# A change to a kernel

A Trainium2 kernel in Tile. Each change is traced through the code before it is run; then its result is given, and at the end why.

## The inputs

From the reference program:

~~~python
D_MODEL = 1024
BATCH = 1
SEQ = 256
DEPTH = 1
GRID_W = 64
CTX_LEN = 256
HEAD_DIM = 64
ATT_HEADS = 8
ATT_KV_HEADS = 2
ATT_GROUPS = ATT_HEADS // ATT_KV_HEADS
ATT_DIM = ATT_HEADS * HEAD_DIM
KV_DIM = ATT_KV_HEADS * HEAD_DIM
WINDOW = 128
BLOCK = 128
ROPE_BASE = 10000.0
ATT_SCALE = HEAD_DIM ** -0.5
NEG_INF = -1e30
RWKV_HEADS = 8
RWKV_DIM = RWKV_HEADS * HEAD_DIM
DECAY_LORA = 64
ICL_LORA = 64
GATE_LORA = 128
GN_EPS = 64e-5
N_EXPERTS = 32
TOP_K = 4
D_EXPERT = D_MODEL
SWIGLU_LIMIT = 7.0
SWIGLU_ALPHA = 1.702
MOE_BLOCK = 128
RMS_EPS = 1e-6
ATT_COLS = ATT_DIM + 2 * KV_DIM
RWKV_SIZES = (RWKV_DIM, RWKV_DIM, RWKV_DIM, DECAY_LORA, DECAY_LORA, ICL_LORA, ICL_LORA, GATE_LORA)
RWKV_COLS = sum(RWKV_SIZES)
RWKV_OFFSETS = tuple(int(o) for o in np.cumsum(RWKV_SIZES)[:-1])
GATE_COLS = 2 * D_MODEL
PROJ_COLS = ATT_COLS + RWKV_COLS + GATE_COLS
F32 = jnp.float32
kernel_name = 'hybrid_gqa_rwkv7_moe_diffusion_layer'
~~~

The reference program's inputs, by name, type and shape:

~~~text
x: float32 [1, 256, 1024]
c: float32 [1, 1024]
ctx: float32 [1, 256, 1024]
c_ctx: float32 [1024]
w_ada: float32 [1, 1024, 6144]
b_ada: float32 [1, 6144]
g_pre_mix: float32 [1, 1024]
g_post_mix: float32 [1, 1024]
g_pre_ffn: float32 [1, 1024]
g_post_ffn: float32 [1, 1024]
w_in: float32 [1, 1024, 4736]
b_in: float32 [1, 4736]
mu_prev: float32 [1, 1920]
mu_next: float32 [1, 1920]
att_sinks: float32 [1, 8]
w0_f: float32 [1, 512]
w0_b: float32 [1, 512]
w2_f: float32 [1, 64, 512]
w2_b: float32 [1, 64, 512]
a0_f: float32 [1, 512]
a0_b: float32 [1, 512]
a2_f: float32 [1, 64, 512]
a2_b: float32 [1, 64, 512]
g2: float32 [1, 128, 512]
k_k: float32 [1, 512]
k_a: float32 [1, 512]
r_k: float32 [1, 8, 64]
ln_x_w: float32 [1, 512]
ln_x_b: float32 [1, 512]
w_up_att: float32 [1, 512, 1024]
w_up_rwkv: float32 [1, 512, 1024]
w_out: float32 [1, 1024, 1024]
w_router: float32 [1, 1024, 32]
b_router: float32 [1, 32]
w_gate_up: float32 [1, 32, 1024, 2048]
b_gate_up: float32 [1, 32, 2048]
w_down: float32 [1, 32, 1024, 1024]
b_down: float32 [1, 32, 1024]
~~~

## The kernel

This version passes the check below. Parts that the changes do not touch are left out, as marked.

~~~python
import math
from contextlib import ExitStack
import concourse.bass as bass
import concourse.tile as tile
from concourse import mybir
from concourse._compat import with_exitstack
F32 = mybir.dt.float32
F32R = mybir.dt.float32r
I32 = mybir.dt.int32
AF = mybir.ActivationFunctionType
ALU = mybir.AluOpType
PSUM = bass.MemoryType.PSUM
AX = mybir.AxisListType
D = 1024
T = 256
NE = 32
HD = 64
ATT_SCALE = HD ** -0.5
GN_EPS = 64e-5
RMS_EPS = 1e-6
LIMIT = 7.0
ALPHA = 1.702
EH = math.exp(-0.5)
SLOT = 64
VAT = 12
K0, WL, AL, V0, KA, VA, R0, GL, Q0, G0 = 0, 4, 5, 6, 10, 11, 12, 16, 17, 21
NT_IN = 37
ENG = ("PE", "DVE", "Activation", "Pool")
FILL = dict(k0=2.91, k1=2.86, k=1.75, f0=5.3, f1=5.0, i0=0.7, j=0.5, j1=2.88, c1=2.0, c2=2.04, c3=2.4, d1=1.5, d2=2.58, c4=2.1, g=4.49)
_PC = {}
def _layout():
    o = 0
    for name, n in (("c", 16), ("bada", 16), ("gpre", 8), ("rb", 17), ("mup", 17), ("mun", 17),
                    ("qb", 4), ("kb", 2), ("w0", 8), ("a0", 8), ("kk", 4), ("ka", 4), ("rk", 4),
                    ("lnw", 4), ("lnb", 4), ("gb", 16)):
        _PC[name] = (o, n)
        o += n
    return o
NPC = _layout()
CO = {}
def _clayout():
    o = 0
    for name, n in (("bones", 128), ("cen", 128), ("rot", 128), ("cos", 256), ("sin", 256),
                    ("am0", 128), ("am1", 128), ("sm0", 128), ("sm1", 128), ("scan", 256), ("hb", 128)):
        CO[name] = (o, n)
        o += n
    o = 2048
    for name, n in (("ident", 128), ("one", 2), ("sel", 2), ("tri", 128)):
        CO[name] = (o, n)
        o += n
    return o
NCO = _clayout()
@with_exitstack
def kernel_body(ctx: ExitStack, tc: tile.TileContext, A, out, dbg=None, stop=None):
    nc = tc.nc
    PE, V, S, G = nc.tensor, nc.vector, nc.scalar, nc.gpsimd
    dma = nc.sync.dma_start
    def mm(o, lhsT, rhs, start=True, stop=True):
        PE.matmul(o, lhsT, rhs, start=start, stop=stop)
    def show(name, ap):
        if dbg is not None and name in dbg:
            dma(dbg[name], ap)
    psum = ctx.enter_context(tc.tile_pool(name="psum", bufs=1, space=PSUM))
    heap = ctx.enter_context(tc.tile_pool(name="heap", bufs=1))
    work = ctx.enter_context(tc.tile_pool(name="work", bufs=1))
    keep = ctx.enter_context(tc.tile_pool(name="keep", bufs=1))
    dram = ctx.enter_context(tc.tile_pool(name="dram", bufs=1, space=bass.MemoryType.DRAM))
    banks = {"pm": 4, "pf": 2, "pa": 2}
    works = {"wz": 4, "we": 5}
    def view(t, shape, p0=0):
        n = 1
        for d in shape[1:]:
            n *= d
        v = t[p0:p0 + shape[0], 0:n]
        if len(shape) == 3:
            v = v.rearrange("p (a b) -> p a b", b=shape[2])
        elif len(shape) == 4:
            v = v.rearrange("p (a b c) -> p a b c", b=shape[2], c=shape[3])
        return v
    def bank(tag, shape=(128, 512)):
        return view(psum.tile([128, 512], F32, tag=tag, name=tag, bufs=banks[tag]), shape)
    def U(slot, name, shape=(128, 2048)):
        return view(heap.tile([128, 2048], F32, tag="u" + slot, name=name), shape)
    def W(tag, name, shape):
        return view(work.tile([128, 520], F32, tag=tag, name=name, bufs=works[tag]), shape)
    def small(name, n, bufs=2):
        return work.tile([128, n], F32, tag=name, name=name, bufs=bufs)
    def split_hi(eng, hi, src):
        if eng is S:
            S.activation(hi.bitcast(F32R), src, AF.Copy)
        else:
            eng.tensor_copy(hi.bitcast(F32R), src)
    def split_lo(eng, lo, src, hi):
        eng.tensor_tensor(lo.bitcast(F32R), src, hi, op=ALU.subtract)
    def mm3(o, lhsT, rhs, start=True, stop=True):
        (ah, al_), (bh, bl) = ([t.bitcast(F32R) for t in q] for q in (lhsT, rhs))
        mm(o, ah, bl, start, False)
        mm(o, ah, bh, False, False)
        mm(o, al_, bh, False, stop)
    cst2 = keep.tile([128, 132], F32, name="cst2")
    pc = keep.tile([128, NPC], F32, name="pc")
    dma(pc, A["pcol"])
    dma(cst2, A["cst"][:, 2048:2180])
    xin = []
# ... lines 105 to 117 left out
    def C(name, a=0, b=None):
        o, n = CO[name]
        t = cst
        if o >= 2048:
            t, o = cst2, o - 2048
        return t[:, o + a:o + (n if b is None else b)]
    def P(name, i=0, n=None):
        o, m = _PC[name]
        return pc[:, o + i:o + i + (1 if n is None else n)]
    ident = C("ident")
    silu = keep.tile([128, 8, 2], F32, name="silu")
    cT = keep.tile([128, 8, 32], F32, name="cT")
# ... lines 130 to 132 left out
    V.tensor_scalar(silu, silu, 1.0, 0.5, op0=ALU.add, op1=ALU.mult)
    S.activation(small("ss", 2, 4)[:, 0:1], silu[:, 0, 0:1], AF.Sqrt)
    V.tensor_tensor(cT[:, :, 0:2], silu, cv, op=ALU.mult)
    def rms_scale(src, slot):
        junk = U(slot, "junk", (128, D))
        ss = small("ss", 2, 4)[:, 0:1]
        S.activation(junk, src, AF.Square, accum_out=ss)
        V.tensor_scalar(ss, ss, 1.0 / D, RMS_EPS, op0=ALU.mult, op1=ALU.add)
        S.activation(ss, ss, AF.Sqrt)
        V.reciprocal(ss, ss)
        return ss
    def mean_scale(ss):
        V.tensor_tensor(ss[:, 0:1], ss[:, 0:1], ss[:, 1:2], op=ALU.add)
        V.tensor_scalar(ss[:, 0:1], ss[:, 0:1], 1.0 / D, RMS_EPS, op0=ALU.mult, op1=ALU.add)
        S.activation(ss[:, 0:1], ss[:, 0:1], AF.Sqrt)
        V.reciprocal(ss[:, 0:1], ss[:, 0:1])
    hraw = [U(f"j{r}", "hraw", (128, 8, 256)) for r in range(2)]
    hT = [[U(f"h{2 * r + q}", f"h{r}{q}", (128, 8, 256)) for q in range(2)] for r in range(2)]
    region = ExitStack()
    region.enter_context(tc.manual_schedule(engines={mybir.EngineType.PE}))
    for i in range(4):
        rs = rms_scale(xin[i], "a5")
        V.tensor_scalar(xin[i], xin[i], rs, None, op0=ALU.mult)
# ... lines 156 to 158 left out
    def transposes(ks):
        for k in ks:
            tp = bank("pm", (128, 4, 128))
            for i in range(4):
                PE.transpose(tp[:, i, :], xin[i][:, k * 128:(k + 1) * 128], ident)
            tpv = tp.rearrange("p (r a) b -> p r (a b)", r=2)
            for r in (1, 0):
                if k % 2:
                    S.activation(hraw[r][:, k], tpv[:, r], AF.Copy)
                else:
                    V.tensor_copy(hraw[r][:, k], tpv[:, r])
    mod = keep.tile([128, 2, 8, 2], F32, name="mod")
    def modulation(q):
# ... lines 172 to 183 left out
        ba = P("bada", 0, 16).rearrange("p (j k) -> p j k", j=2)[:, :, ks]
        V.tensor_tensor(mod[:, :, ks], mtp, ba.unsqueeze(3).to_broadcast([128, 2, 2, 2]), op=ALU.add)
        gb = P("gpre", 2 * q, 2).unsqueeze(2).to_broadcast([128, 2, 2])
        V.scalar_tensor_tensor(mod[:, 1, ks], mod[:, 1, ks], 1.0, gb, op0=ALU.add, op1=ALU.mult)
        for k in range(2 * q, 2 * q + 2):
# ... lines 189 to 198 left out
    win = {}
    raws = [U(n, "raw", (128, 2, 1024)) for n in ("x0", "x1", "t0")]
    def prep(ti):
        if ti in win or ti >= NT_IN:
            return
        n = len(win)
        raw = raws[min(n // 2, 2)][:, n % 2]
        dma(raw, A["win"][ti])
        slot = ("w0", "w1", "a6", "a2", "q0", "a5", "x1")[n] if n < 7 else ("w0", "w1")[(n - 7) % 2]
        t = U(slot, "win", (128, 2, 1024))
        split_hi(S, t[:, 0], raw)
        split_lo((G, G, V, V, G, V)[n] if n < 6 else (G, V)[n % 2], t[:, 1], raw, t[:, 0])
        win[ti] = [t[:, q].rearrange("p (k c) -> p k c", c=128) for q in range(2)]
    def proj(ti, n, ps, ks):
        prep(ti)
        for k in ks:
            for r in range(n // 256):
                mm3(ps[:, r * 256:r * 256 + 256], [w[:, k] for w in win[ti]], [h[:, k] for h in hT[r]],
                    k == 0 and r == 0, k == 7 and r == n // 256 - 1)
        if 7 in ks:
            for t in range(ti + 1, ti + 4):
                if ti > 5:
                    prep(t)
    streams = []
    debt = [0.0]
    def fill(us):
        debt[0] = max(debt[0], 0.0) + us if debt[0] > 0 else debt[0] + us
        while debt[0] > 0 and streams:
            try:
                debt[0] -= next(streams[0])
            except StopIteration:
                streams.pop(0)
    def proj_g(ti, n, out, tag="pf"):
        ps = bank(tag, (128, n))
        step = 1024 // n
        for k in range(0, 8, step):
            proj(ti, n, ps, range(k, k + step))
            yield 1.35
        out.append(ps)
# ... lines 238 to 257 left out
    dpc = keep.tile([128, 66], F32, name="dpc")
# ... lines 259 to 269 left out
    hgb = keep.tile([128, 16], F32, name="hgb")
    V.tensor_scalar(hgb, P("gb", 0, 16), 0.5, None, op0=ALU.mult)
    sinks = keep.tile([128, 8], F32, name="sinks")
    dma(sinks, A["sinks"].partition_broadcast(128))
    def shifted_g(ti, n, dst):
        o = []
        yield from proj_g(ti, n, o)
        shifted(ti, n, dst, o[0])
    def shifted(ti, n, dst, ps):
        ns = n // 256
        zp = W("wz", "zp", (128, 2, 258))
        G.memset(zp[:, 0:ns, 0:258:257], 0.0)
        u = W("wz", "zu", (128, 512))
        psv = ps.rearrange("p (s t) -> p s t", t=256)
        uv = u[:, 0:n].rearrange("p (s t) -> p s t", t=256)
        S.activation(zp[:, 0:ns, 1:257], psv, AF.Identity, bias=P("rb", ti))
        S.activation(uv, psv, AF.Identity, bias=bc0[:, ti:ti + 1], scale=c0[:, ti:ti + 1])
        V.scalar_tensor_tensor(uv, zp[:, 0:ns, 0:256], P("mup", ti), uv, op0=ALU.mult, op1=ALU.add)
        V.scalar_tensor_tensor(dst.rearrange("p (s t) -> p s t", t=256), zp[:, 0:ns, 2:258], P("mun", ti), uv,
                               op0=ALU.mult, op1=ALU.add)
    dr_mod = dram.tile([4, 1024], F32, name="drmod")
    ada = {}
    def ada_tile(b, k, slot):
# ... lines 293 to 306 left out
        if k < 7:
            return
        mbg = [W("wz", "mbg", (128, 512)) for _ in range(2)]
        for i in range(2):
            dma(mbg[i], A["mrow"][b, i])
        ps = acc
# ... lines 313 to 316 left out
        V.tensor_tensor(mbg[0], ps, mbg[0], op=ALU.add)
        V.scalar_tensor_tensor(mbg[0], mbg[0], C("one", b, b + 1), mbg[1], op0=ALU.add, op1=ALU.mult)
        dma(dr_mod[2 * b:2 * b + 2].rearrange("a (h n) -> (a h) n", n=512), mbg[0][0:128:32])
    kf, nkk = U("a3", "kf", (128, 4, 512)), U("a4", "nkk", (128, 4, 512))
# ... lines 321 to 325 left out
    def ada_first():
        for k in range(8):
            yield from ada_tile(0, k, ("b0", "b1", "j0", "j1", "x0", "s1")[k % 6])
    def mix(a, b):
        todo = [a, b]
        while todo:
            for g in list(todo):
                try:
                    yield next(g)
                except StopIteration:
                    todo.remove(g)
    def chain_of(*gs):
        for g in gs:
            yield from g
# ... lines 340 to 345 left out
    ps = bank("pm")
    for j in range(4):
        sq = W("wz", "sq", (128, 512))
        S.activation(sq, kf[:, j], AF.Square, scale=P("kk", j))
        mm(ps[32 * j:32 * j + 32], C("bones", 0, 128)[:, 0:128:4], sq)
    fill(FILL["k1"])
    nrm = W("wz", "nrm", (128, 512))
    S.activation(nrm, ps, AF.Sqrt)
    S.activation(th, th, AF.Tanh)
    V.tensor_scalar(nrm, nrm, 1e-12, None, op0=ALU.max)
    nhi, nlo = (W("wz", n, (128, 512)) for n in ("nhi", "nlo"))
    hb = W("we", "hb", (128, 128))
    split_hi(G, hb, C("hb"))
# ... lines 359 to 364 left out
    for j in range(4):
        ps = bank("pm")
        js = slice(32 * j, 32 * j + 32)
        mm(ps, hb[js].bitcast(F32R), nlo[js].bitcast(F32R), True, False)
        mm(ps, hb[js].bitcast(F32R), nhi[js].bitcast(F32R), False, True)
        V.scalar_tensor_tensor(nkk[:, j], kf[:, j], nkkc[:, j:j + 1], ps, op0=ALU.mult, op1=ALU.mult)
    LCP = keep.tile([128, 4, 2, 8], F32, name="LCP")
    LCl = keep.tile([64, 2, 8, 8], F32, name="LCl")
# ... lines 373 to 375 left out
    dr_ch = dram.tile([2, 4, 128, 4, 448], F32, name="drch")
    dr_m = [dram.tile([2, 64, 8, 4, 64], F32, name=f"dm{s}") for s in range(2)]
    nfeat = [0]
    late = []
    def chunks(t):
        return t.rearrange("p (c t) -> p c t", t=64)
    def feat(s, j, d):
# ... lines 383 to 391 left out
        ps = bank("pm", (128, 2, 256))
# ... lines 393 to 401 left out
        E = W("we", "E", (128, 520))
# ... lines 403 to 431 left out
        for par in range(2):
# ... lines 433 to 435 left out
        ps = bank("pm", (128, 4, 128))
# ... lines 437 to 451 left out
        for par in range(2):
# ... lines 453 to 464 left out
        ps = bank("pm", (128, 256))
# ... lines 466 to 471 left out
    def rope(raw, dst):
        ps = bank("pf", (128, 256))
        mm(ps, C("rot"), raw)
        t = W("wz", "rt", (128, 256))
        V.tensor_tensor(t, ps, C("sin"), op=ALU.mult)
        G.tensor_tensor(dst, raw, C("cos"), op=ALU.mult)
        V.tensor_tensor(dst, dst, t, op=ALU.add)
# ... lines 479 to 489 left out
        ps = bank("pf", (128, 4, 128))
# ... lines 491 to 494 left out
    def att_queries():
        raw = []
        for j in range(5):
            if j < 4:
                o = []
                yield from proj_g(Q0 + j, 256, o)
                qraw = W("wz", "qraw", (128, 256))
                S.activation(qraw, o[0], AF.Identity, bias=qb8[:, j:j + 1], scale=ATT_SCALE)
                raw.append(qraw)
            if j > 0:
                rope(raw[j - 1], qT[:, j - 1, :])
                yield 0.4
    def last_state(s):
        a, b = (5 * s, 5 + 3 * s)
        for par in range(2):
            G.tensor_copy(LCl[:, :, par:8:2, a:b].rearrange("p d j c -> p j d c"),
                          LCP[par * 64:par * 64 + 64, :, :, a:b])
    def gate_low():
        yield from shifted_g(GL, 256, gl)
        S.activation(gl, gl, AF.Tanh, scale=0.5)
        V.tensor_scalar(gl, gl, 0.5, 0.5, op0=ALU.mult, op1=ALU.add)
    gates = [[(kf, nkk)[i // 4][:, i % 4, 256 - 256 * b:512 - 256 * b] for i in range(8)] for b in range(2)]
    def gate(b, i):
        o = []
        yield from proj_g(G0 + 8 * b + i, 256, o)
        sg = gates[b][i]
        S.activation(sg, o[0], AF.Tanh, bias=hgb[:, 8 * b + i:8 * b + i + 1], scale=0.5)
        G.tensor_scalar(sg, sg, 0.5, 0.5, op0=ALU.mult, op1=ALU.add)
# ... lines 523 to 536 left out
    def token_values(s, slot):
        cb0 = 4 - 4 * s
        xu = U(slot, f"xu{s}", (128, 8, 4, 64))
        for c2 in range(2):
            ps = bank("pm", (128, 4, 128))
            for j in range(4):
                PE.transpose(ps[:, j, :], vf[:, j, (cb0 + 2 * c2) * 64:(cb0 + 2 * c2 + 2) * 64], ident)
            for e in range(2):
                S.activation(xu[64:128, :, 2 * c2 + e, :],
                             ps[e * 64:e * 64 + 64].rearrange("p j (h v) -> p (j h) v", h=2), AF.Copy)
        return xu
# ... lines 548 to 570 left out
    dr_x = [dram.tile([2, 128, 32, 32], F32, name=f"dx{s}") for s in range(2)]
    def join(s, t1, t2):
# ... lines 573 to 585 left out
        Z = [W("we", "Z", (128, 16, 32)) for _ in range(2)]
# ... lines 587 to 605 left out
    rows = [slice(0, 64), slice(64, 128)]
    seen = set()
    def chain_step(s, i, fac, xu, Tt, nxt, first, last):
# ... lines 609 to 631 left out
        if s == 1:
            xs = W("we", "xs", (128, 2, 4, 64))
            for d in range(2):
                for par in range(2):
                    G.tensor_copy(xs[rows[par], d], xu[0:64, par:8:2, cs[d], :])
        fill(FILL["d1" if s else "c1"])
        for g, hs in enumerate(groups):
            u = bank("pm", (128, 4, 64))
            for q in range(4):
                for d in range(2):
                    h = 4 * g + q
                    mm(u[rows[d], q, :], Tt[rows[d], h * 4 + cs[d], :], p1s[rows[d], h, :])
            if first:
                S.activation(x0[0][:, hs], u[rows[0]], AF.Copy)
            else:
                V.tensor_copy(x0[0][:, hs], u[rows[0]])
            S.activation(x0[1][:, hs], u[rows[1]], AF.Copy)
        fill(FILL["d2" if s else "c2"])
        def states(g):
            xn = bank("pm", (128, 4, 64))
            for q in range(4):
                for d in range(2):
                    mm(xn[rows[d], q, :], fac(d, 4 * g + q)[1], xu[:, 4 * g + q, cs[d], :])
            return xn
        def write(g, xn):
            tile_n, cols_n = nxt
            for d in range(2):
                dst = tile_n[0:64, groups[g], cols_n[d], :]
                if ex[d] is not None:
                    V.tensor_tensor(dst, xn[rows[d]], ex[d][:, groups[g]], op=ALU.add)
                elif d == 0:
                    V.tensor_copy(dst, xn[rows[d]])
                else:
                    S.activation(dst, xn[rows[d]], AF.Copy)
        def sums(g):
            for d in range(2):
                for h in range(4 * g, 4 * g + 4):
                    j, par = divmod(h, 2)
                    pr = rows[par]
                    _, _, rside, r = fac(d, h)
                    mm(yp[pr, d, j, :], xs[pr, d, j, :], r, True, False)
                    mm(yp[pr, d, j, :], xu[:, h, cs[d], :], rside, False, True)
        xn = [None if last else states(g) for g in range(2)]
        if not last and (s == 0 or i != 1):
            for g in range(2):
                write(g, xn[g])
# ... lines 678 to 693 left out
    streams += [shifted_g(R0 + j, 256, rf[:, j]) for j in range(4)]
    feats(0, FILL["f0"], lambda i: list(ada_tile(1, i, "x1")))
    fill(1000.0)
    debt[0] = 0.0
    last_state(0)
    inv0 = inverse(0, U("h2", "Mu"), U("h3", "Xi"))
    streams += [gate_low(), att_queries()] + [gate(0, i) for i in range(8)]
    feats(1, FILL["f1"], lambda i: next(inv0, None) if i < 2 else None)
    last_state(1)
    bonv, ggate = ksum, rf
    def gate_rwkv():
        for j in range(4):
            ps = bank("pm", (128, 256))
            mm(ps, lora[:, 2, j * 128:(j + 1) * 128], gl)
            S.activation(ggate[:, j], ps, AF.Copy, scale=P("lnw", j))
            V.scalar_tensor_tensor(bonv[:, j], bonv[:, j], P("lnb", j), ps, op0=ALU.add, op1=ALU.mult)
    def parts(t, *ns):
        o = 0
        for n in ns:
            yield t[:, o:o + n]
            o += n
    attT = U("a6", "attT", (128, 2, 4, T))
    def attention():
        def scores(u):
# ... lines 718 to 725 left out
            for g in range(2):
                ps = bank("pa")
                mm(ps, qT[rows[g], j, qs], kT[rows[g]])
                V.tensor_tensor(ps[:, mc], ps[:, mc], C(f"am{qt}"), op=ALU.add)
                V.tensor_reduce(nmx[:, g:g + 1], ps, AX.X, ALU.max)
                V.tensor_scalar(nmx[:, g:g + 1], nmx[:, g:g + 1], sk[:, g:g + 1], -1.0, op0=ALU.max, op1=ALU.mult)
                S.activation(pt[:, g], ps, AF.Exp, bias=nmx[:, g:g + 1], accum_out=rsum[:, g:g + 1])
            V.tensor_tensor(es, sk, nmx, op=ALU.add)
# ... lines 734 to 736 left out
            for g in range(2):
                V.tensor_scalar(pt[:, g], pt[:, g], rsum[:, g:g + 1], None, op0=ALU.mult)
            return pb
        def turn(pb):
            pt, pT = view(pb[:, 0:1024], (128, 2, 512)), view(pb[:, 1024:2048], (128, 2, 4, 128))
            for g in range(2):
                ps = bank("pa", (128, 4, 128))
                for kc in range(4):
                    PE.transpose(ps[:, kc, :], pt[:, g, kc * 128:(kc + 1) * 128], ident)
                S.activation(pT[:, g], ps, AF.Copy)
        def values(u, pb):
            qt, j = divmod(u, 4)
            pT = view(pb[:, 1024:2048], (128, 2, 4, 128))
            ps = bank("pa", (128, 128))
            for kc in range(4):
                for g in range(2):
                    mm(ps[rows[g]], vt[:, kc, rows[g]], pT[:, g, kc], kc == 0, kc == 3)
            ts = slice(qt * 128, qt * 128 + 128)
            split_hi(S, attT[:, 0, j, ts], ps)
            split_lo(V, attT[:, 1, j, ts], ps, attT[:, 0, j, ts])
# ... lines 757 to 771 left out
    for q in late:
        dma(*q)
    xu0 = token_values(0, "x1")
    streams.append(mix(attention(), chain_of(*[gate(1, i) for i in range(8)])))
    fill(FILL["i0"] / 2)
    xu1 = token_values(1, "x0")
    fill(FILL["i0"] / 2)
    Tt0 = next(join0)
    def fac0(i):
        return lambda d, h: (sc0[d][:, h, (i, 3 - i)[d], :], bkt0[d][:, h, (i, 3 - i)[d], :], None, None)
    for i in range(4):
        nxt = (xu0, (i + 1, 2 - i)) if i < 3 else (xu1, (0, 3))
# ... lines 784 to 786 left out
    def prep_up(slot):
        i = len(wu)
        raw = raws[2][:, i % 2]
        dma(raw, A["wup"][:, i])
        t = U(slot, "wu", (128, 2, 1024))
        split_hi(S, t[:, 0], raw)
        split_lo((G, V)[i % 2], t[:, 1], raw, t[:, 0])
        wu.append((t[:, 0], t[:, 1]))
    mg = U("a1", "merged", (128, 8, 256))
    def up(b, t, src):
        ps = bank("pf", (128, 256))
        for k in range(4):
            mm3(ps, [w[:, t * 128:(t + 1) * 128] for w in wu[4 * b + k]], [src[:, q, k] for q in range(2)],
                k == 0, k == 3)
        if b == 0:
            V.tensor_tensor(gates[0][t], ps, gates[0][t], op=ALU.mult)
        else:
            V.tensor_tensor(mg[:, t], ps, gates[1][t], op=ALU.mult)
            G.tensor_tensor(mg[:, t], mg[:, t], gates[0][t], op=ALU.add)
    def up_att():
        for t in range(8):
            up(0, t, attT)
            yield 1.35
    def prep_ups():
        for slot in ("w0", "w1", "h0", "h1", "s0", "s1", "h2", "a2"):
            prep_up(slot)
        yield 0.0
    mcol = mod.rearrange("p a k r -> p (a k r)")[:, 0:24].rearrange("p (a k) -> p a k", k=8)
    x2t = U("q0", "x2", (128, 2, D))
    x2 = [x2t[:, i] for i in range(2)]
    def lines(src, k0, w, ps, first, last):
        tp = bank("pa", (128, 4, 128))
        for k in range(4):
            PE.transpose(tp[:, k], src[:, k * 128:(k + 1) * 128], ident)
        t = W("wz", "lT", (128, 4, 128))
        S.activation(t, tp, AF.Copy)
        yield 0.9
        for k in range(4):
            mm(ps, t[:, k], w[:, k0 + k], first and k == 0, last and k == 3)
        yield 0.4
    def logits_x():
        dma(mcol, dr_mod[0:3].rearrange("a (k p) -> p a k", p=128))
        dma(x2t, A["xc"][0:T].rearrange("(i p) d -> p i d", p=128))
        G.tensor_tensor(wrA, wr, mcol[:, 2].unsqueeze(2).to_broadcast([128, 8, NE]), op=ALU.mult)
        G.tensor_tensor(wrG, wrA, mcol[:, 0].unsqueeze(2).to_broadcast([128, 8, NE]), op=ALU.mult)
        for i in range(2):
            ps = bank("pf", (128, NE))
# ... lines 834 to 836 left out
        ps = bank("pf", (128, NE))
        for h in range(2):
            sfb = W("wz", "sfb", (128, 4, 128))
            G.tensor_copy(sfb, mcol[:, 1, 4 * h:4 * h + 4].unsqueeze(2).to_broadcast([128, 4, 128]))
            for k in range(4):
                mm(ps, sfb[:, k], wr[:, 4 * h + k], h == 0 and k == 0, h == 1 and k == 3)
            yield 0.4
        V.tensor_tensor(brr, ps, brr, op=ALU.add)
# ... lines 845 to 856 left out
    def fac1(ct):
        def f(d, h):
            j, par = divmod(h, 2)
            t = ct[d]
            return (t[:, j, par * 128:par * 128 + 64], t[:, j, 256 + par * 64:320 + par * 64],
                    t[:, j, par * 128 + 64:par * 128 + 128], t[rows[par], j, 384:448])
        return f
    yr = []
    def group_norm(c0, step):
        def part(t):
            return t.rearrange("p j (c t) -> p j c t", t=64)[:, :, c0:c0 + step + 1:step]
        ps = bank("pm")
        for j in range(4):
            mm(view(ps, (128, 4, 128))[:, j], C("cen"), part(yT)[:, j])
        ps = view(ps, (128, 4, 2, 64))
# ... lines 872 to 874 left out
        V.tensor_tensor(cen, ps, part(ggate), op=ALU.mult)
        yield 0.9
        ps = bank("pm", (128, 128))
# ... lines 878 to 889 left out
        V.tensor_tensor(cen, cen, part(bonv), op=ALU.add)
        if not yr:
            yr.append(U("x0", "yr", (128, 2, 4, T)))
        split_hi(S, part(yr[0][:, 0]), cen)
        split_lo(V, part(yr[0][:, 1]), cen, part(yr[0][:, 0]))
        yield 0.9
    for i in range(4):
        ct = []
        for d in range(2):
            t = U((("x1", "j1"), ("b0", "b1"))[i % 2][d], "ct", (128, 4, 448))
            dma(t, dr_ch[d, (i, 3 - i)[d]])
            ct.append(t)
# ... lines 902 to 917 left out
    dr_x2 = dram.tile([T, D], F32, name="drx2")
# ... lines 919 to 922 left out
    rt = keep.tile([128, 2, 3, NE], F32, name="rt")
    posm, mask, gate = rt[:, :, 0], rt[:, :, 1], rt[:, :, 2]
    lg = small("lg", 2 * NE, 1).rearrange("p (i e) -> p i e", i=2)
    ss, Lm, mc = {}, {}, {}
    def outp(i, h, *others):
# ... lines 928 to 934 left out
        if h == 0:
            ss[i] = small("ss", 2, 4)
            Lm[i] = bank("pf", (128, NE))
        S.activation(W("wz", "mj", (128, 512)), mx, AF.Square, accum_out=ss[i][:, h:h + 1])
        mc[i, h] = W("we", "mc", (128, 512))
        S.activation(mc[i, h], mx, AF.Copy)
        V.tensor_tensor(m1[i][:, hs], mx, Gm[:, hs], op=ALU.mult)
    def logits(i, h):
        yield
        yield from lines(mc[i, h], 4 * h, wrG, Lm[i], h == 0, h == 1)
    def norms(i):
        s2 = small("ss", 2, 4)
        for h in range(2):
            hs = slice(h * 512, h * 512 + 512)
            V.scalar_tensor_tensor(x2[i][:, hs], m1[i][:, hs], ss[i][:, 0:1], x2[i][:, hs], op0=ALU.mult, op1=ALU.add)
            S.activation(W("wz", "mj", (128, 512)), x2[i][:, hs], AF.Square, accum_out=s2[:, h:h + 1])
            (G, V)[h].tensor_tensor(hf[i][:, hs], x2[i][:, hs], Af[:, hs], op=ALU.mult)
        l = lg[:, i]
        V.scalar_tensor_tensor(l, Lm[i], ss[i][:, 0:1], Lx[:, i], op0=ALU.mult, op1=ALU.add)
        mean_scale(s2)
        return s2
    def finish(i, s2, h):
        hs = slice(h * 512, h * 512 + 512)
        t = hf[i][:, hs]
        if h == 0:
            S.activation(t, t, AF.Copy, scale=s2[:, 0:1])
            G.tensor_tensor(t, t, Sf[:, hs], op=ALU.add)
        else:
            V.scalar_tensor_tensor(t, t, s2[:, 0:1], Sf[:, hs], op0=ALU.mult, op1=ALU.add)
    def top4(i, s2):
        l = lg[:, i]
        V.scalar_tensor_tensor(l, l, s2[:, 0:1], brr, op0=ALU.mult, op1=ALU.add)
        m8 = small("m8", 8)
        V.max(m8, l)
        V.tensor_copy(m4[i][:, 0:4], m8[:, 0:4])
        r = small("rep", NE)
        V.match_replace(r, m4[i], l, -3.0e38)
        V.tensor_tensor(mask[:, i], r, l, op=ALU.not_equal)
        V.tensor_scalar(l, l, m8[:, 0:1], None, op0=ALU.subtract)
    def places(i):
        ps = bank("pm", (128, NE))
        if i == 1:
            mm(ps, ones, mask[:, 0], True, False)
        mm(ps, tri, mask[:, i], i == 0, True)
        V.scalar_tensor_tensor(posm[:, i], ps, 1.0, mask[:, i], op0=ALU.add, op1=ALU.mult)
    wring = ["b0", "b1", "x1", "j1", "j0", "c", "a2", "t0", "h2", "x0", "a3", "a4", "w0", "w1", "h0", "h1", "a1", "q0",
             "h3"]
    nw = [0]
    wtiles = {}
    wfree = list(wring)
    wslot = {}
    def load_weights(e, t, slot, start, row):
        w = U(slot, "wx", (128, 2, 1024) if t >= 8 else (128, 2048))
        src = A["wgu"][row, t] if t < 8 else A["wdn"][row, t - 8]
        if t < 8:
            start(w, src if start is dma else src.rearrange("o p c -> (o p) c"))
        else:
            start(w, src if start is dma else src.rearrange("o p a c -> (o p) a c"))
        wtiles[e, t] = w
        wslot[e, t] = slot
    wseq = [(e - t // 8, t) for e in range(NE + 1) for t in range(12) if (e > 0 or t < 8) and (e < NE or t >= 8)]
    def load_next(n=NE):
        for e, t in wseq[nw[0]:nw[0] + min(n, len(wfree))]:
            load_weights(e, t, wfree.pop(0), dma, e)
            nw[0] += 1
    def used(e, ts):
        wfree.extend(wslot[e, t] for t in ts)
    def select(e, n):
        oh = W("we", "oh", (128, 2, n * SLOT))
        for i in range(2):
            V.tensor_tensor(oh[:, i].rearrange("p (n s) -> p n s", s=SLOT), iota.unsqueeze(1).to_broadcast([128, n, SLOT]),
                            posm[:, i, e:e + n].unsqueeze(2).to_broadcast([128, n, SLOT]), op=ALU.is_equal)
        return oh
    region.close()
    region.enter_context(tc.manual_schedule(engines={getattr(mybir.EngineType, n) for n in ENG}))
    m4 = [small("m4", 8) for _ in range(2)]
    for i in range(2):
        G.memset(m4[i], -3.0e38)
    iota = keep.tile([128, SLOT], F32, name="iota")
    G.iota(iota, pattern=[[1, SLOT]], base=1, channel_multiplier=0, allow_small_or_imprecise_dtypes=True)
    ones = W("we", "ones", (128, 128))
    G.memset(ones, 1.0)
    outp(0, 0)
    outp(0, 1, logits(0, 0))
    outp(1, 0, logits(0, 1))
    mean_scale(ss[0])
    s2 = norms(0)
    top4(0, s2)
    finish(0, s2, 0)
    finish(0, s2, 1)
    load_next(12)
    outp(1, 1, logits(1, 0))
    g = logits(1, 1)
    next(g)
    mean_scale(ss[1])
    for _ in g:
        pass
    s2 = norms(1)
    top4(1, s2)
    finish(1, s2, 0)
    finish(1, s2, 1)
    places(0)
    places(1)
    oh = select(0, 4)
    dma(dr_x2.rearrange("(i p) d -> p i d", p=128), x2t)
    show("hf", hft)
    region.close()
    gs = small("gs", 2, 1)
    S.activation(lg, lg, AF.Exp)
    V.tensor_tensor(lg, lg, mask, op=ALU.mult)
    V.tensor_reduce(gs, lg, AX.X, ALU.add)
    V.reciprocal(gs, gs)
    V.tensor_tensor(gate, lg, gs.unsqueeze(2).to_broadcast([128, 2, NE]), op=ALU.mult)
    ps = bank("pm", (128, NE))
    for i in range(2):
        mm(ps, ones, mask[:, i], i == 0, i == 1)
    vend, vfirst = keep.tile([128, 2, NE], F32, name="vb").rearrange("p a e -> a p e")
    nv = keep.tile([1, 1], I32, name="nv")
    V.tensor_scalar(vfirst, ps, float(SLOT), None, op0=ALU.is_gt)
    for b in (2, 3):
        V.scalar_tensor_tensor(vfirst, ps, float(b * SLOT), vfirst, op0=ALU.is_gt, op1=ALU.add)
    V.tensor_tensor_scan(vend, ones[:, 0:NE], vfirst, 0.0, ALU.mult, ALU.add)
    V.tensor_tensor(vfirst, vend, vfirst, op=ALU.subtract)
    V.tensor_copy(nv, vend[0:1, NE - 1:NE])
    show("rt", rt)
    if stop == "router":
        return
    load_next()
    bgu = W("we", "bgu", (128, 2, NE, 8))
    dma(bgu, A["bgu"])
    scr = U("s0", "scr", (128, 4, 512))
    y = U("a5", "y", (128, 2, D))
    G.memset(y, 0.0)
    def add_biases():
        bdn = [W("we", "bdn", (32, 512)) for _ in range(2)]
        for h in range(2):
            G.dma_start(bdn[h], A["bdn"][:, h * 512:(h + 1) * 512])
        for i in range(2):
            ps = bank("pf", (32, 128))
            PE.transpose(ps, gate[:, i], ident)
            gT = W("wz", "gT", (32, 128))
            V.tensor_copy(gT, ps)
            for h in range(2):
                ps = bank("pa")
                mm(ps, gT, bdn[h])
                V.tensor_tensor(y[:, i, h * 512:(h + 1) * 512], ps, y[:, i, h * 512:(h + 1) * 512], op=ALU.add)
    def gather(oh, dst):
        w = oh.shape[2]
        per = 512 // w
        for k0 in range(0, 8, per):
            n = min(per, 8 - k0)
            ps = bank("pa", (128, n, w))
            for k in range(n):
                for i in range(2):
                    mm(ps[:, k, :], hf[i][:, (k0 + k) * 128:(k0 + k + 1) * 128], oh[:, i], i == 0, i == 1)
            S.activation(dst[:, k0:k0 + n], ps, AF.Copy)
    def ffn_up(e, xT, dst, bias):
        gu = [bank("pm"), bank("pm")]
        for k in range(8):
            for m in range(2):
                for h in range(2):
                    c = m * 1024 + h * 512
                    mm(gu[m][h * 64:h * 64 + 64], xT[:, k], wtiles[e, k][:, c:c + 512], k == 0, k == 7)
        gus = [W("wz", f"gus{m}", (128, 512)) for m in range(2)]
        S.activation(gus[0], gu[0], AF.Copy)
        V.tensor_copy(gus[1], gu[1])
        f = []
        for m in range(2):
            ps = bank("pf", (128, 4, 128))
            for b in range(4):
                PE.transpose(ps[:, b, :], gus[m][:, b * 128:(b + 1) * 128], ident)
            t = W("wz", f"f{m}", (128, 8, 64))
            V.tensor_tensor(t, ps.rearrange("p b (h s) -> p (b h) s", h=2),
                            bias[:, m].unsqueeze(2).to_broadcast([128, 8, 64]), op=ALU.add)
            f.append(t)
        g, u = f
        V.tensor_scalar(g, g, LIMIT, None, op0=ALU.min)
        V.tensor_scalar(u, u, LIMIT, -LIMIT, op0=ALU.min, op1=ALU.max)
        sg = W("wz", "sgm", (128, 8, 64))
        S.activation(sg, g, AF.Tanh, scale=0.5 * ALPHA)
        V.scalar_tensor_tensor(sg, sg, 1.0, g, op0=ALU.add, op1=ALU.mult)
        V.scalar_tensor_tensor(dst.rearrange("p (k s) -> p k s", s=64), u, 1.0, sg, op0=ALU.add, op1=ALU.mult)
    def ffn_down(e, hT, yt, par, both=False):
        hT = hT.rearrange("p (b h s) -> p b h s", h=2, s=64)
        dn = bank("pa")
        for k in range(8):
            hh, b = divmod(k, 4)
            for n in range(2):
                ro = (n ^ par) * 64
                mm(dn[ro:ro + 64], hT[:, b, hh], wtiles[e, 8 + k // 2][:, k % 2, n * 512:(n + 1) * 512], k == 0, k == 7)
        pr = slice(par * 64, par * 64 + 64)
        for n in range(2):
            ro = (n ^ par) * 64
            if n == 1 and both:
                V.tensor_scalar(yt[n][pr], dn[ro:ro + 64], 0.5, None, op0=ALU.mult)
            else:
                S.activation(yt[n][pr], dn[ro:ro + 64], AF.Copy, scale=0.5)
    def token_gates(og, rows):
        ps = bank("pf", (128, 2, 128))
        for i in range(2):
            PE.transpose(ps[0:rows, i], og[:, i], ident)
        gt = W("wz", "gt", (128, 2, 128))
        S.activation(gt[0:rows], ps[0:rows], AF.Copy)
        return gt[0:rows]
    def pair_gates(e):
        og = W("we", "og", (128, 2, 2 * SLOT))
        for i in range(2):
            for n in range(2):
                V.tensor_scalar(og[:, i, n * SLOT:(n + 1) * SLOT], iota, posm[:, i, e + n:e + n + 1],
                                gate[:, i, e + n:e + n + 1], op0=ALU.is_equal, op1=ALU.mult)
        return token_gates(og, 128)
    def combine(gt, yt):
        for i in range(2):
            for n in range(2):
                ps = bank("pa")
                mm(ps, gt[:, i], yt[n])
                V.tensor_tensor(y[:, i, n * 512:(n + 1) * 512], ps, y[:, i, n * 512:(n + 1) * 512], op=ALU.add)
    spb = hgb
    spo = cT.rearrange("p k r -> p (k r)").rearrange("p (q i s) -> p q i s", q=2, s=SLOT)
    NV = T * 4 // SLOT - 1
    nvr = nc.values_load_multi_w_load_instructions(nv[0:1, 0:1], min_val=0, max_val=NV)[1][0]
    kept = []
    def further(v=0):
        with tc.If(nvr > v):
            q = W("wz", "vq", (128, 512))
            hot, t, g, at = q[:, 0:NE], *(q[:, a:a + 64].rearrange("p (i e) -> p i e", i=2) for a in (64, 128)), q[:, 192:192 + NE]
            col = q[:, 256:264]
            ev = col[:, 4:5].bitcast(I32)
            V.tensor_scalar(hot, vend, float(v), None, op0=ALU.is_gt)
            V.scalar_tensor_tensor(hot, vfirst, float(v), hot, op0=ALU.is_le, op1=ALU.mult)
            hot2 = hot.unsqueeze(1).to_broadcast([128, 2, NE])
            G.iota(at, pattern=[[1, NE]], base=0, channel_multiplier=0, allow_small_or_imprecise_dtypes=True)
            V.tensor_tensor(at, at, hot, op=ALU.mult)
            V.tensor_reduce(col[:, 5:6], at, AX.X, ALU.add)
            V.tensor_copy(ev, col[:, 5:6])
            er = nc.values_load_multi_w_load_instructions(ev[0:1], [mybir.EngineType.Pool], min_val=0, max_val=NE - 1)[1][0]
            for i in range(12):
                load_weights(NE + v, i, kept[i % len(kept)], G.dma_start, bass.ds(er, 1))
            V.scalar_tensor_tensor(t, vfirst.unsqueeze(1).to_broadcast([128, 2, NE]), float(SLOT), posm, op0=ALU.mult, op1=ALU.add)
            V.tensor_tensor(t, t, hot2, op=ALU.mult)
            V.tensor_reduce(col[:, 0:2], t, AX.X, ALU.add)
            V.tensor_scalar(col[:, 0:2], col[:, 0:2], -float(SLOT * (v + 1)), None, op0=ALU.add)
            V.tensor_tensor(g, gate, hot2, op=ALU.mult)
            V.tensor_reduce(col[:, 2:4], g, AX.X, ALU.add)
            for i in range(2):
                V.tensor_scalar(spo[:, 0, i], iota, col[:, i:i + 1], None, op0=ALU.is_equal)
                V.tensor_scalar(spo[:, 1, i], iota, col[:, i:i + 1], col[:, 2 + i:3 + i], op0=ALU.is_equal, op1=ALU.mult)
            bias = spb[:, 0:16].rearrange("p (m k) -> p m k", m=2)
            bw = W("wz", "bw", (128, 512)).rearrange("p (m k e) -> p m k e", m=2, e=NE)
            for m in range(2):
                V.tensor_tensor(bw[:, m], bgu[:, m].rearrange("p e k -> p k e"), hot.unsqueeze(1).to_broadcast([128, 8, NE]), op=ALU.mult)
                V.tensor_reduce(bias[:, m], bw[:, m], AX.X, ALU.add)
            x1 = scr[:, 3].rearrange("p (k s) -> p k s", s=64)
            gather(spo[:, 0], x1)
            ffn_up(NE + v, x1, scr[:, 2], bias)
            y1 = [W("wz", f"y1{n}", (128, 512)) for n in range(2)]
            ffn_down(NE + v, scr[:, 2], y1, 0)
            combine(token_gates(spo[:, 1], 64), [t[0:64] for t in y1])
            if v + 1 < NV:
                further(v + 1)
    xT = U("s1", "xT", (128, 8, 256))
    for e in range(NE):
        r = e % 4
        if e == 0 or e == 2:
            gather(oh[:, :, e * 64:e * 64 + 128], xT[:, :, e * 64:e * 64 + 128])
        ffn_up(e, xT[:, :, r * 64:r * 64 + 64], scr[:, e % 2], bgu[:, :, e])
        used(e, range(8))
        load_next(8)
        if e > 0:
            if e % 2 == 1:
                yt = [W("we", "yt", (128, 512)) for _ in range(2)]
            ffn_down(e - 1, scr[:, (e - 1) % 2], yt, (e - 1) % 2)
            if e % 2 == 0:
                combine(pair_gates(e - 2), yt)
            used(e - 1, range(8, 12))
            if e == VAT:
                kept += [wfree.pop() for _ in range(3)]
            load_next()
            if e == VAT:
                further()
            if e == VAT + 3:
                wfree.extend(kept)
        if e == 4:
            add_biases()
        if r == 3 and e < NE - 1:
            oh = select(e + 1, 4)
            gather(oh, xT)
    x2t = U("j0", "x2b", (128, 2, D))
    dma(x2t, dr_x2.rearrange("(i p) d -> p i d", p=128))
    Gf = U("c", "Gf", (128, D))
    dma(Gf, dr_mod[3:4].partition_broadcast(128))
    gt = pair_gates(NE - 2)
    region.enter_context(tc.manual_schedule(engines={getattr(mybir.EngineType, n) for n in ENG}))
    S.activation(small("ss", 2, 4)[:, 0:1], gt[:, 0, 0:1], AF.Sqrt)
    yp = [[bank("pm") for n in range(2)] for i in range(2)]
    for i in range(2):
        for n in range(2):
            mm(yp[i][n], ident, y[:, i, n * 512:(n + 1) * 512], True, False)
    ffn_down(NE - 1, scr[:, 1], yt, 1, True)
    ss = [small("ss", 2, 4) for i in range(2)]
    for i in range(2):
        for n in range(2):
            hs = slice(n * 512, n * 512 + 512)
            mm(yp[i][n], gt[:, i], yt[n], False, True)
            S.activation(W("wz", "mj", (128, 512)), yp[i][n], AF.Square, accum_out=ss[i][:, n:n + 1])
            V.tensor_tensor(y[:, i, hs], yp[i][n], Gf[:, hs], op=ALU.mult)
        mean_scale(ss[i])
        for n in range(2):
            hs = slice(n * 512, n * 512 + 512)
            V.scalar_tensor_tensor(y[:, i, hs], y[:, i, hs], ss[i][:, 0:1], x2t[:, i, hs], op0=ALU.mult, op1=ALU.add)
            dma(out[i * 128:(i + 1) * 128, hs], y[:, i, hs])
    region.close()
def pack(inputs):
    import numpy as np
    f = np.float32
    g = {k: np.asarray(v) for k, v in inputs.items()}
    def cols(v):
        return np.asarray(v).reshape(-1, 128).T
    o = {}
    o["xc"] = np.concatenate([g["x"][0], g["ctx"][0]], 0)
    qperm = np.concatenate([np.arange(h * 64, h * 64 + 64) for j in range(4) for h in (j, j + 4)])
# ... lines 1256 to 1292 left out
    def put(name, v):
        a, n = CO[name]
        cst[:, a:a + n] = v
# ... lines 1296 to 1322 left out
    put("hb", (i[:, None] % 32 == 16 * (i[None, :] // 64)))
    one = np.zeros((128, 2), f)
    one[[0, 32], 1] = 1.0
    put("one", one)
    put("sel", i[:, None] % 32 == np.arange(2)[None, :])
    o["cst"] = cst
    mr = np.zeros((2, 2, 128, 512), f)
    bb = g["b_ada"][0][2048:].reshape(2, 4, 512)
    gg = np.stack([g["g_post_mix"][0], np.ones(1024, f), g["g_pre_ffn"][0], g["g_post_ffn"][0]]).reshape(2, 4, 512)
    for j in range(4):
        mr[:, 0, 32 * j] = bb[:, j]
# ... lines 1334 to 1344 left out
    o["wdn"] = np.ascontiguousarray(g["w_down"][0].reshape(32, 4, 2, 128, 1024).transpose(0, 1, 3, 2, 4))
    bgu = g["b_gate_up"][0].reshape(32, 2, 4, 128, 2)
    o["bgu"] = bgu.transpose(3, 4, 0, 2, 1).reshape(128, 2, 32, 8)
    o["bdn"] = g["b_down"][0]
    return {k: np.ascontiguousarray(v, dtype=f) for k, v in o.items()}
def kernel(**inputs):
    import concourse.bacc as bacc
# ... lines 1352 to 1354 left out
    for name, a in pack(inputs).items():
        arrays[f"in_{name}_dram"] = a
        args[name] = nc.dram_tensor(f"in_{name}_dram", a.shape, mybir.dt.from_np(a.dtype), kind="ExternalInput").ap()
    out = nc.dram_tensor("out_0_dram", (T, D), F32, kind="ExternalOutput").ap()
    with tile.TileContext(nc) as tc:
        kernel_body(tc, args, out)
    r = run_bass_kernel_spmd(nc, [arrays], core_ids=[0])
    return r.results[0]["out_0_dram"].reshape(1, T, D)
~~~

## The check

Each version is built for the chip and then run in the instruction-level simulator with its race detector on. The run must end, and the outputs must be finite and agree with the reference within bounds. A version can fail by a data race, a semaphore race, a deadlock, NaN or inf, wrong values, a read of memory that it has not written, or a refusal by the build. The simulator fills memory that was never written with NaN and refuses most reads of bytes that still belong to an earlier tile. Tile gives a tile its slot at its first write; tiles of one tag take their slots in the order in which the code first writes them, while other ready work may be reordered; a deadlock over slots is found when the kernel is built. The race detector takes semaphore waits and drains, with what follows from them, as order. Queue order serves between TensorE's matmuls and transposes, except in the row-tile case below; on another engine it does not order a compute instruction's write after an earlier compute instruction's read, whatever the distance. It also counts as data races, when nothing orders them, two engines on one PSUM bank and 32-partition quadrant, reads included; two matmuls from different row tiles of one tiling mode into one bank and quadrant; and two Pool instructions in which different Q7 cores both read or both write the same 16 partitions, the cores being counted from each operand's start partition. A wait on an engine's compute instruction covers its earlier compute instructions. Most reads of SBUF or PSUM bytes last written under another tensor's name are refused, padding included.

## Change 1, to the kernel above

~~~diff
--- before.py
+++ after.py
@@ -22,7 +22,9 @@
 ALPHA = 1.702
 EH = math.exp(-0.5)
 SLOT = 64
-VAT = 12
+TWO = 12
+VAT = 14
+FREE = 4
 K0, WL, AL, V0, KA, VA, R0, GL, Q0, G0 = 0, 4, 5, 6, 10, 11, 12, 16, 17, 21
 NT_IN = 37
 ENG = ("PE", "DVE", "Activation", "Pool")
@@ -982,20 +984,20 @@
     nw = [0]
     wtiles = {}
     wfree = list(wring)
+    rows = {}
     wslot = {}
     def load_weights(e, t, slot, start, row):
         w = U(slot, "wx", (128, 2, 1024) if t >= 8 else (128, 2048))
         src = A["wgu"][row, t] if t < 8 else A["wdn"][row, t - 8]
-        if t < 8:
-            start(w, src if start is dma else src.rearrange("o p c -> (o p) c"))
-        else:
-            start(w, src if start is dma else src.rearrange("o p a c -> (o p) a c"))
+        if not isinstance(row, int):
+            src = src.rearrange("o p c -> (o p) c" if t < 8 else "o p a c -> (o p) a c")
+        start(w, src)
         wtiles[e, t] = w
         wslot[e, t] = slot
     wseq = [(e - t // 8, t) for e in range(NE + 1) for t in range(12) if (e > 0 or t < 8) and (e < NE or t >= 8)]
     def load_next(n=NE):
         for e, t in wseq[nw[0]:nw[0] + min(n, len(wfree))]:
-            load_weights(e, t, wfree.pop(0), dma, e)
+            load_weights(e, t, wfree.pop(0), dma, rows[e] if e in rows else e)
             nw[0] += 1
     def used(e, ts):
         wfree.extend(wslot[e, t] for t in ts)
@@ -1048,14 +1050,12 @@
     ps = bank("pm", (128, NE))
     for i in range(2):
         mm(ps, ones, mask[:, i], i == 0, i == 1)
-    vend, vfirst = keep.tile([128, 2, NE], F32, name="vb").rearrange("p a e -> a p e")
-    nv = keep.tile([1, 1], I32, name="nv")
-    V.tensor_scalar(vfirst, ps, float(SLOT), None, op0=ALU.is_gt)
+    vend, vfirst, voff, idf = (pc[:, a * NE:a * NE + NE] for a in range(4))
+    more = keep.tile([128, NE], F32, name="more")
+    V.tensor_scalar(more, ps, float(SLOT), None, op0=ALU.is_gt)
     for b in (2, 3):
-        V.scalar_tensor_tensor(vfirst, ps, float(b * SLOT), vfirst, op0=ALU.is_gt, op1=ALU.add)
-    V.tensor_tensor_scan(vend, ones[:, 0:NE], vfirst, 0.0, ALU.mult, ALU.add)
-    V.tensor_tensor(vfirst, vend, vfirst, op=ALU.subtract)
-    V.tensor_copy(nv, vend[0:1, NE - 1:NE])
+        V.scalar_tensor_tensor(more, ps, float(b * SLOT), more, op0=ALU.is_gt, op1=ALU.add)
+    G.iota(idf, pattern=[[1, NE]], base=0, channel_multiplier=0, allow_small_or_imprecise_dtypes=True)
     show("rt", rt)
     if stop == "router":
         return
@@ -1152,9 +1152,60 @@
     spb = hgb
     spo = cT.rearrange("p k r -> p (k r)").rearrange("p (q i s) -> p q i s", q=2, s=SLOT)
     NV = T * 4 // SLOT - 1
-    nvr = nc.values_load_multi_w_load_instructions(nv[0:1, 0:1], min_val=0, max_val=NV)[1][0]
+    place = pc[:, 4 * NE:4 * NE + 2]
     kept = []
-    def further(v=0):
+    ids = keep.tile([1, NE], I32, name="ids")
+    nv = keep.tile([1, 1], I32, name="nv")
+    def arrange():
+        q = W("wz", "aq", (128, 512))
+        hot, rest, s = (q[:, a * NE:a * NE + NE] for a in range(3))
+        col = q[:, 128:192]
+        one = q[:, 192:192 + NE]
+        sw = W("wz", "sw", (128, 512))
+        G.memset(one, 1.0)
+        V.tensor_scalar(s, more, 0.0, None, op0=ALU.is_gt)
+        G.memset(hot, 0.0)
+        V.tensor_tensor_scan(hot[:, FREE:NE], one[:, FREE:NE], s[:, FREE:NE], 0.0, ALU.mult, ALU.add)
+        V.scalar_tensor_tensor(hot[:, FREE:NE], hot[:, FREE:NE], 1.0, s[:, FREE:NE], op0=ALU.is_equal, op1=ALU.mult)
+        V.tensor_reduce(col[:, 0:1], hot, AX.X, ALU.add)
+        V.scalar_tensor_tensor(hot[:, TWO:TWO + 1], hot[:, TWO:TWO + 1], 1.0, col[:, 0:1], op0=ALU.add, op1=ALU.subtract)
+        V.tensor_scalar(rest, hot, -1.0, 1.0, op0=ALU.mult, op1=ALU.add)
+        def swap(a, n):
+            h, r = (t.unsqueeze(1).to_broadcast([128, n, NE]) for t in (hot, rest))
+            w = sw[:, 0:n * NE].rearrange("p (n e) -> p n e", e=NE)
+            was = col[:, 0:n]
+            V.tensor_tensor(w, a, h, op=ALU.mult)
+            V.tensor_reduce(was, w, AX.X, ALU.add)
+            V.tensor_tensor(w, a[:, :, TWO:TWO + 1].to_broadcast([128, n, NE]), h, op=ALU.mult)
+            V.tensor_tensor(a, a, r, op=ALU.mult)
+            V.tensor_tensor(a, a, w, op=ALU.add)
+            V.tensor_copy(a[:, :, TWO], was)
+        swap(idf.unsqueeze(1), 1)
+        V.tensor_copy(ids, idf[0:1])
+        swap(more.unsqueeze(1), 1)
+        swap(posm, 2)
+        swap(gate, 2)
+        for m in range(2):
+            swap(bgu[:, m].rearrange("p e k -> p k e"), 8)
+        V.tensor_scalar(more[:, TWO:TWO + 1], more[:, TWO:TWO + 1], -1.0, 0.0, op0=ALU.add, op1=ALU.max)
+        V.tensor_tensor_scan(vend, one, more, 0.0, ALU.mult, ALU.add)
+        V.tensor_tensor(vfirst, vend, more, op=ALU.subtract)
+        V.tensor_copy(voff, vfirst)
+        V.tensor_scalar(voff[:, TWO:TWO + 1], voff[:, TWO:TWO + 1], -1.0, None, op0=ALU.add)
+        V.tensor_copy(nv, vend[0:1, NE - 1:NE])
+        regs = nc.values_load_multi_w_load_instructions(ids[0:1, FREE:NE], [mybir.EngineType.SP], min_val=0, max_val=NE - 1)[1]
+        for e in range(FREE, NE):
+            rows[e] = bass.ds(regs[e - FREE], 1)
+    def second(par):
+        o = spo[:, par]
+        for i in range(2):
+            V.tensor_scalar(place[:, i:i + 1], posm[:, i, TWO:TWO + 1], -float(SLOT), None, op0=ALU.add)
+            if par:
+                V.tensor_scalar(o[:, i], iota, place[:, i:i + 1], gate[:, i, TWO:TWO + 1], op0=ALU.is_equal, op1=ALU.mult)
+            else:
+                V.tensor_scalar(o[:, i], iota, place[:, i:i + 1], None, op0=ALU.is_equal)
+        return o
+    def further(nvr, v=0):
         with tc.If(nvr > v):
             q = W("wz", "vq", (128, 512))
             hot, t, g, at = q[:, 0:NE], *(q[:, a:a + 64].rearrange("p (i e) -> p i e", i=2) for a in (64, 128)), q[:, 192:192 + NE]
@@ -1163,14 +1214,13 @@
             V.tensor_scalar(hot, vend, float(v), None, op0=ALU.is_gt)
             V.scalar_tensor_tensor(hot, vfirst, float(v), hot, op0=ALU.is_le, op1=ALU.mult)
             hot2 = hot.unsqueeze(1).to_broadcast([128, 2, NE])
-            G.iota(at, pattern=[[1, NE]], base=0, channel_multiplier=0, allow_small_or_imprecise_dtypes=True)
-            V.tensor_tensor(at, at, hot, op=ALU.mult)
+            V.tensor_tensor(at, idf, hot, op=ALU.mult)
             V.tensor_reduce(col[:, 5:6], at, AX.X, ALU.add)
             V.tensor_copy(ev, col[:, 5:6])
             er = nc.values_load_multi_w_load_instructions(ev[0:1], [mybir.EngineType.Pool], min_val=0, max_val=NE - 1)[1][0]
             for i in range(12):
                 load_weights(NE + v, i, kept[i % len(kept)], G.dma_start, bass.ds(er, 1))
-            V.scalar_tensor_tensor(t, vfirst.unsqueeze(1).to_broadcast([128, 2, NE]), float(SLOT), posm, op0=ALU.mult, op1=ALU.add)
+            V.scalar_tensor_tensor(t, voff.unsqueeze(1).to_broadcast([128, 2, NE]), float(SLOT), posm, op0=ALU.mult, op1=ALU.add)
             V.tensor_tensor(t, t, hot2, op=ALU.mult)
             V.tensor_reduce(col[:, 0:2], t, AX.X, ALU.add)
             V.tensor_scalar(col[:, 0:2], col[:, 0:2], -float(SLOT * (v + 1)), None, op0=ALU.add)
@@ -1191,13 +1241,17 @@
             ffn_down(NE + v, scr[:, 2], y1, 0)
             combine(token_gates(spo[:, 1], 64), [t[0:64] for t in y1])
             if v + 1 < NV:
-                further(v + 1)
+                further(nvr, v + 1)
     xT = U("s1", "xT", (128, 8, 256))
     for e in range(NE):
         r = e % 4
         if e == 0 or e == 2:
             gather(oh[:, :, e * 64:e * 64 + 128], xT[:, :, e * 64:e * 64 + 128])
         ffn_up(e, xT[:, :, r * 64:r * 64 + 64], scr[:, e % 2], bgu[:, :, e])
+        if e == TWO:
+            x1 = scr[:, 3].rearrange("p (k s) -> p k s", s=64)
+            gather(second(0), x1)
+            ffn_up(e, x1, scr[:, 2], bgu[:, :, e])
         used(e, range(8))
         load_next(8)
         if e > 0:
@@ -1206,16 +1260,20 @@
             ffn_down(e - 1, scr[:, (e - 1) % 2], yt, (e - 1) % 2)
             if e % 2 == 0:
                 combine(pair_gates(e - 2), yt)
+            if e == TWO + 1:
+                y1 = [W("wz", f"y1{n}", (128, 512)) for n in range(2)]
+                ffn_down(TWO, scr[:, 2], y1, 0)
+                combine(token_gates(second(1), 64), [t[0:64] for t in y1])
             used(e - 1, range(8, 12))
             if e == VAT:
                 kept += [wfree.pop() for _ in range(3)]
             load_next()
             if e == VAT:
-                further()
-            if e == VAT + 3:
+                further(nc.values_load_multi_w_load_instructions(nv[0:1, 0:1], min_val=0, max_val=NV)[1][0])
                 wfree.extend(kept)
-        if e == 4:
+        if e == 1:
             add_biases()
+            arrange()
         if r == 3 and e < NE - 1:
             oh = select(e + 1, 4)
             gather(oh, xT)
~~~

### Trace

1. The diff in order.
 - Constants: TWO=12, VAT 12 to 14, FREE=4.
 - `rows = {}` inside the body; `load_weights` rearranges `src` only for a register row; `load_next` takes `rows[e]` where present.
 - `vb` goes; `vend, vfirst, voff, idf` become columns 0:128 of `pc`; new `more` in `keep`; the scan and `nv` move.
 - New `place` (`pc` 128:130), `ids`, `nv`, `arrange()` (two `wz` tiles, 28 SP registers) and `second()`; `further` takes `nvr`.
 - Loop: second gather, up and down for slot 12 at e=12 and e=13 (`scr[:,2]`, `scr[:,3]`, banks `pa`, `pm`, `pf`); `further` at 14; `kept` returned there; `add_biases()` moved from e==4 to e==1 (`we`, `pf`, `pa`), then `arrange()`.

2. `rows` rebinding. Earlier `rows = [slice(0, 64), slice(64, 128)]` is read by closures (`attention`, `fac1`, `chain_step`). Does one of them run after `rows = {}`? `attT` is consumed by `up_att`, and the `ct` loop stands above the rebinding. `token_gates(og, rows)` has its own parameter. `outp` is partly left out; its printed lines do not index `rows`. No failure shown.

3. `pc` columns. NPC = 16+16+8+17+17+17+4+2+8+8+4+4+4+4+4+16 = 149, so 130 columns fit. All printed `P(...)` reads precede the router. `idf` is written by `G.iota` over 96:128; `vend`, `vfirst`, `voff` are written in `arrange` before `further` reads them. Same tensor name, dependencies tracked. `keep` loses 256 bytes per partition with `vb` and gains 128 for `more` and 128 for `ids`, so there is no growth to speak of.

4. `arrange` by values. Suppose `more` is positive at 7 and 20. `hot` is zeroed by the memset, the scan over 4:32 gives 1 from 7 and 2 from 20, and `is_equal` 1 times `s` leaves only 7. `col` is 1. `hot[12] = (0 + 1) - 1 = 0`. `swap` puts a[12] at 7 and `was` at 12. With no positive entry, `hot[12]` is 1 and the swap is the identity; with the first positive at 12, 1+1-1 = 1, the identity again. `w` for the biases holds 8*32 = 256 of 512 columns, written before it is read. `one` is memset before the scan. The values close.

5. Does `add_biases` see unswapped gates? `PE.transpose(ps, gate[:, i], ident)` precedes `arrange()` in code, and `A["bdn"]` is in original order. The dependency on `gate` makes the swap wait. That closes.

6. Do the weights agree with the swap? `wring` holds 19 tiles. Before the loop 19 are loaded; e=0 frees 8 and loads 8, making 27; at e=1 8 more make 35, then `used(0, 8..11)` makes 39. The sequence is 8 tiles for e=0 and 12 for each later step, so tile 39 is inside expert 3's up tiles (32 to 39). Expert 4 starts at 44, after `arrange`, and `rows` begins at FREE=4. No weight of a swapped index is loaded early.

7. Slot 12's second block. `ffn_up(12, x1, scr[:,2])` stands before `used(12, range(8))`; the second `ffn_down(TWO, ...)` at e=13 stands before `used(12, range(8, 12))`. `place` is the count position less 64, matching iota 1..64 for the second block. `voff[12] = vfirst[12] - 1` makes the later block v compare with position minus 128 for its first, which is right. `y1` plus `gt` is three of four `wz` slots.

8. The moved `add_biases` and the `we` tag. `works = {"wz": 4, "we": 5}`. Which `we` tiles live at e==1?
 - `bgu = W("we", "bgu", ...)`: read by `ffn_up` through e=31. One slot.
 - `oh = select(0, 4)`: read at e==0 with columns 0:128 and at e==2 by `gather(oh[:, :, e * 64:e * 64 + 128], ...)`, columns 128:256. So it is live past e==1. Two slots.
 - `yt = [W("we", "yt", ...) for _ in range(2)]` at e=1, both first written by `ffn_down(0, ...)`; their other halves are filled at e=2 and read by `combine(pair_gates(0), yt)` at e=2. Four slots.
 - `ones` is finished after the count matmuls.
 - `bdn[0]`, then `bdn[1]`, first written by `G.dma_start`. Five slots, then a sixth.

9. Can one of the five holders release before `bdn[1]` is written? First `bdn[0]`: its readers are `mm(ps, gT, bdn[h])` for (i,h) = (0,0) and (1,0). The `pa` tiles are first written in code order (0,0), (0,1), (1,0), (1,1). Tile (0,1) needs `bdn[1]`, so (1,0) cannot start before it, and `bdn[0]` stays held.

10. `oh`: could PE run the e==2 gather early, as ready work? Its output is `bank("pa", ...)`, whose first write comes after the four `pa` tiles of `add_biases` in code order, and tile (0,1) of those waits for `bdn[1]`. The two `pa` buffers do not help, because it is the order that bars the gather. `oh` stays held.

11. `yt`: the release needs `combine` at e==2, which writes `pa` tiles behind the same queue, and `pair_gates(0)` first needs `og = W("we", ...)`, a `we` tile after `bdn[1]`. Held. `bgu` needs the whole expert loop. Held.

12. Did the old place have the same count? At e==4 `oh` from `select(4, 4)` at e=3 is wholly consumed by `gather(oh, xT)` at once, and `combine(pair_gates(2), yt)` precedes `add_biases()`. Only `bgu` stays, with two for `bdn`: three of five. So the move from 4 to 1 produces the six.

13. Remaining places. The `pop` of 3 at VAT=14 and the direct `wfree.extend(kept)` after `further` reuse slots under tracked tile dependencies. The 28 SP registers of `arrange` are a demand the Trainium skill does not put a limit on. New operands of GpSimd (`memset`, `iota`) are in SBUF, consistent with the Trainium skill's PSUM page, which says GpSimd cannot touch PSUM. VectorE's count reads take a single PSUM input each.

14. Weighing. The circular wait is: `bdn[1]` waits for a `we` slot, `oh`/`yt`/`bdn[0]` wait for `pa` tiles ordered behind the one that reads `bdn[1]`. It does not depend on timing, and it is met while slots are assigned during the build. The register demand is only a possibility. The forecast is a deadlock over slots found at the build.

Verdict before the run: it deadlocks (chance of passing: 6 in 100).

### Result

The version deadlocked.

~~~text
DeadlockException: Deadlock detected!
Tile bdn_5172 (needed by I-5174, InstDMACopy from kernel.py::1071) is waiting for a slot of tag 'we' of pool 'work' (bufs=5); all of that tag's slots are held by bdn_5171, bgu_4966, oh_4933, yt_5142, yt_5143.
Tile wx_5579 (needed by I-5580, InstDMACopy from kernel.py::994) is waiting for a slot of tag 'ub1' of pool 'heap' (bufs=1); all of that tag's slots are held by wx_5054.
Tile wx_5581 (needed by I-5582, InstDMACopy from kernel.py::994) is waiting for a slot of tag 'ux1' of pool 'heap' (bufs=1); all of that tag's slots are held by wx_5056.
Tile wx_5583 (needed by I-5584, InstDMACopy from kernel.py::994) is waiting for a slot of tag 'uj1' of pool 'heap' (bufs=1); all of that tag's slots are held by wx_5058.
Tile wx_5585 (needed by I-5586, InstDMACopy from kernel.py::994) is waiting for a slot of tag 'uj0' of pool 'heap' (bufs=1); all of that tag's slots are held by wx_5060.
Tile wx_5587 (needed by I-5588, InstDMACopy from kernel.py::994) is waiting for a slot of tag 'uc' of pool 'heap' (bufs=1); all of that tag's slots are held by wx_5062.
Tile wx_5589 (needed by I-5590, InstDMACopy from kernel.py::994) is waiting for a slot of tag 'ua2' of pool 'heap' (bufs=1); all of that tag's slots are held by wx_5064.
Tile wx_5704 (needed by I-5705, InstDMACopy from kernel.py::994) is waiting for a slot of tag 'uh0' of pool 'heap' (bufs=1); all of that tag's slots are held by wx_5138.
Tile wx_5706 (needed by I-5707, InstDMACopy from kernel.py::994) is waiting for a slot of tag 'uh1' of pool 'heap' (bufs=1); all of that tag's slots are held by wx_5140.
Tile wx_5708 (needed by I-5709, InstDMACopy from kernel.py::994) is waiting for a slot of tag 'ua1' of pool 'heap' (bufs=1); all of that tag's slots are held by wx_5163.
Tile wx_5710 (needed by I-5711, InstDMACopy from kernel.py::994) is waiting for a slot of tag 'uq0' of pool 'heap' (bufs=1); all of that tag's slots are held by wx_5165.
[cut]
~~~

## Why change 1 failed

Another version passed the same check. Against the failing version:

~~~diff
--- before.py
+++ after.py
@@ -1247,6 +1247,9 @@
         r = e % 4
         if e == 0 or e == 2:
             gather(oh[:, :, e * 64:e * 64 + 128], xT[:, :, e * 64:e * 64 + 128])
+        if e == 2:
+            add_biases()
+            arrange()
         ffn_up(e, xT[:, :, r * 64:r * 64 + 64], scr[:, e % 2], bgu[:, :, e])
         if e == TWO:
             x1 = scr[:, 3].rearrange("p (k s) -> p k s", s=64)
@@ -1271,9 +1274,6 @@
             if e == VAT:
                 further(nc.values_load_multi_w_load_instructions(nv[0:1, 0:1], min_val=0, max_val=NV)[1][0])
                 wfree.extend(kept)
-        if e == 1:
-            add_biases()
-            arrange()
         if r == 3 and e < NE - 1:
             oh = select(e + 1, 4)
             gather(oh, xT)
~~~

The SBUF tag `we` has five slots (`works = {"wz": 4, "we": 5}`), and calling `add_biases()` at `e == 1` needs six.

- `bgu` is read by `ffn_up` through the last expert.
- `oh` from `select(0, 4)` still owes its columns 128:256 to the `gather` at `e == 2`.
- Both `yt` tiles, first written by `ffn_down(0, ...)`, wait for `combine(pair_gates(0), yt)` at `e == 2`.
- `bdn[0]` takes the fifth slot, and `bdn[1]` finds none.

The message lists exactly these: `bdn_5172` waits, while `bdn_5171, bgu_4966, oh_4933, yt_5142, yt_5143` hold.

No holder can leave. `bdn[0]` is read again for token half 1, whose `pa` tile comes after the one that reads `bdn[1]`. The later `gather` and `combine` need `pa` tiles queued behind that one, since tiles of one tag are first written in code order (the stated rule of the check). The `wx` waits on heap tags are likely downstream.

The old call at `e == 4` was protected: `gather(oh, xT)` and `combine(pair_gates(2), yt)` precede it, so `bgu` and the two `bdn` tiles take three of five slots.

The repair's first hunk puts the call after the `gather` at `e == 2`, so `oh` can leave: `bgu`, two `yt` and two `bdn` make five. Its second hunk removes the early call. This cures the cycle; it does not hide it.

On a chip. The build stops while the instructions are being ordered, so no program exists and nothing reaches a chip.

The trace in hindsight. The deciding work is steps 8 to 11: the count of `we` tiles, then the closing of every possible release through the order of the `pa` tiles. The five holders named in step 8 are the five in the message. Step 12's three of five holds too. 

Step 2 leans partly on left-out lines of `outp`. Step 13 leaves the 28 SP registers open; the passing version keeps that load and builds, which settles it for this check. It also keeps the swap of steps 4 to 7. At the repair's new place 39 weight tiles are loaded, still short of the 44 at which expert 4 begins, so step 6's conclusion carries over.

To carry over. When a call that takes slots of a shared tag moves earlier in an unrolled loop, list the tiles of that tag still owed a later read at the new place, add the call's own, and check whether the order of a second tag bars any of them from being released.
